# A change to a kernel

A Trainium2 kernel in raw Bass. Each change is traced through the code before it is run; then its result is given, and at the end why.

## The inputs

From the reference program:

~~~python
D_MODEL = 1024
BATCH = 1
SEQ = 256
DEPTH = 2
DEC_BATCH = 8
DEC_SEQ = 1
PAST_LEN = 256
PAGE_SIZE = 128
D_MIX = D_MODEL
HEAD_DIM = 64
GROUP_W = D_MIX // 4
C_A = GROUP_W
CONV_A_W = 31
H_B = GROUP_W // HEAD_DIM
DV_B = HEAD_DIM
DK_B = HEAD_DIM // 2
GLA_RANK = 16
GLA_TAU = 16.0
GLA_CHUNK = 64
C_C = GROUP_W
CONV_C_W = 3
H_D = GROUP_W // HEAD_DIM
DH_D = HEAD_DIM
Q_BLOCK = 128
FORGET_BIAS_INIT = 3.0
D_FF = ((8 * D_MODEL // 3 + 127) // 128) * 128
EPS = 1e-6
NEG_INF = -1e30
OFF_A = 0
N_A = 2 * C_A
OFF_B = OFF_A + N_A
N_B = 2 * H_B * DK_B + 2 * H_B * DV_B + GLA_RANK
OFF_C = OFF_B + N_B
N_C = 3 * C_C
OFF_D = OFF_C + N_C
N_D = 3 * H_D * DH_D + H_D
N_IN = OFF_D + N_D
kernel_name = 'hymba_style_conformer_gla_shortconv_fox_decoder_step'
F32 = jnp.float32
~~~

The reference program's inputs, by name, type and shape:

~~~text
x_prompt: float32 [1, 256, 1024]
x_sample: float32 [8, 1, 1024]
state_conv_a: float32 [2, 8, 30, 256]
state_gla: float32 [2, 8, 4, 32, 64]
state_conv_c: float32 [2, 8, 2, 256]
cache_k: float32 [2, 20, 128, 4, 64]
cache_v: float32 [2, 20, 128, 4, 64]
cache_logf: float32 [2, 20, 128, 4]
page_table: int32 [8, 2]
ffn1_pre_g: float32 [2, 1024]
ffn1_post_g: float32 [2, 1024]
ffn1_w_gate: float32 [2, 1024, 2816]
ffn1_w_up: float32 [2, 1024, 2816]
ffn1_w_down: float32 [2, 2816, 1024]
mix_pre_g: float32 [2, 1024]
mix_post_g: float32 [2, 1024]
w_in: float32 [2, 1024, 2836]
w_out: float32 [2, 1024, 1024]
a_conv_w: float32 [2, 31, 256]
a_conv_b: float32 [2, 256]
a_ln_g: float32 [2, 256]
a_ln_b: float32 [2, 256]
b_gate_w2: float32 [2, 16, 128]
b_gate_b: float32 [2, 128]
b_out_norm_g: float32 [2, 256]
c_conv_w: float32 [2, 3, 256]
d_forget_b: float32 [2, 4]
ffn2_pre_g: float32 [2, 1024]
ffn2_post_g: float32 [2, 1024]
ffn2_w_gate: float32 [2, 1024, 2816]
ffn2_w_up: float32 [2, 1024, 2816]
ffn2_w_down: float32 [2, 2816, 1024]
~~~

## The kernel

This version passes the check below. Parts that the changes do not touch are left out, as marked.

~~~python
from contextlib import ExitStack
import concourse.bass as bass
from concourse import mybir
F32 = mybir.dt.float32
F32R = mybir.dt.float32r
I32 = mybir.dt.int32
ALU = mybir.AluOpType
ACT = mybir.ActivationFunctionType
AX = mybir.AxisListType
P = 128
L = 2
D = 1024
TP, TD = 256, 8
NT = TP + TD
KD = D // P
FF = 2816
KF = FF // P
NPOOL, PAGE, NPAGES = 20, 128, 2
EPS = 1e-6
LN_HALF = -0.6931471805599453
TAPS_A, TAPS_C = 31, 3
H = 4
# ... lines 23 to 29 stand in the diff
ORDER = list(PHASES)
# ... lines 31 to 34 left out
PAR = {}
# ... lines 36 to 38 left out
    PAR[_n] = _at
    _at += _w
NPAR = _at
# ... lines 42 to 59 stand in the diff
    with ExitStack() as ctx:
        def sb(name, shape, dt=F32, scope=ctx):
            return scope.enter_context(nc.sbuf_tensor(name, shape, dt))
# ... lines 63 to 66 left out
        ymix = yg
# ... lines 68 to 71 left out
        par = sb("par", [P, NPAR])
        gain0 = sb("gain0", [P, KD])
        con = sb("con", [P, NCON])
        biases = sb("biases", [P, 3])
        rs_y = sb("rs_y", [P, NT])
        rs_h = sb("rs_h", [P, NT])
        ln_t = sb("ln_t", [P, NT])
        y_acc = sb("y_acc", [P, NT])
        h_acc = sb("h_acc", [P, NT])
# ... lines 81 to 90 left out
        proj = sb("proj", [P, 24, NT])
# ... lines 92 to 96 left out
        o_rs = lvf[:, 2 * NT:4 * NT].rearrange("p (a b) -> p a b", a=2)
# ... lines 98 to 101 left out
            scores = sb("scores", [P, 512], F32, scope)
# ... lines 103 to 108 stand in the diff
        kdt = sb("kdt", [P, 2, P])
        state = sb("state", [P, H, H * DV])
        v_diag = state[:, :, :].rearrange("p a (b v) -> p (a b) v", v=DV)
        st_tmp = sb("st_tmp", [P, TD, DV])
        sg = sb("sg", [P, 2, NT])
        a_pad = sb("a_pad", [P, 2, TAPS_A - 1 + TP])
# ... lines 115 to 122 left out
        a_dec = sb("a_dec", [P, 2, TD, TAPS_A])
# ... lines 124 to 129 left out
        d_all = sb("d_all", [P, 2, TP])
# ... lines 131 to 141 stand in the diff
        ub += [quad[:, h * 512:(h + 1) * 512] for h in range(2)]
        mb = [quad[:, h * 512:(h + 1) * 512] for h in range(2, 4)]
        mb += [ctx.enter_context(nc.psum_tensor(f"mb{i}", [P, 512], F32)) for i in range(6, 8)]
        NORM = mb[3][:, 0:NT]
        fox_bank = (mb[0], mb[1], ub[2], ub[3])
        S = {n: ctx.enter_context(nc.semaphore(n)) for n in per}
# ... lines 148 to 152 left out
        def sig(name, times=1, n=1):
            tally[name] = tally.get(name, 0) + n * times
            return S[name], n
        def at(l, name, k):
            assert not isinstance(k, int) or k + INIT.get(name, 0) > 0, (name, k)
            return S[name], l * per[name] + k + INIT.get(name, 0)
        def const(name, cols, part=P):
            return con[0:part, CON[name]:CON[name] + cols]
        ident, ones, blk = const("ident", P), const("ones", P), const("blk", P)
# ... lines 162 to 205 left out
        def multiply_unit(eng, out, slot, x_hi, x_lo, tiles, k0, first, last, reps, ready=None):
# ... lines 207 to 325 left out
        def _(pe):
# ... lines 327 to 366 left out
            def after(l, **counts):
                pe.wait_ge(setup, 16 * 3)
                for name, k in counts.items():
                    pe.wait_ge(*at(l, name, k))
            def rows(i):
                return slice(CH * i, CH * (i + 1))
            def gla_level(l, i):
                if i == 0:
                    after(l, b_qs=1)
                    k_in, q_in = proj[:, BK, :], proj[:, BQ, :]
                else:
                    after(l, b_kt=i, b_qbl=i)
                    k_in, q_in = lv[:, 4 + i % 2, :], q_lv[:, i % 2, :]
                if i >= 1:
                    after(l, b_msk=i)
                for c in range(4):
                    for h in range(H):
                        r, col = slice(DK * h, DK * (h + 1)), h * 512 + c // 2 * CH
                        mm = pe.matmul(quad[rows(c % 2), col:col + CH], k_in[r, c * CH:(c + 1) * CH], q_in[r, c * CH:(c + 1) * CH],
                                       start=True, stop=True)
                mm.then_inc(*sig("b_sc"))
            def transposes(bank, src, name):
                for g in range(2):
                    for j in range(2):
                        mm = pe.transpose(bank[:, (2 * g + j) * P:(2 * g + j + 1) * P], src[:, j, g * P:(g + 1) * P], ident)
                mm.then_inc(*sig(name))
# ... lines 393 to 404 stand in the diff
                after(l, b_vt=1, b_kdt=1, b_msk=7)
                for c in range(4):
                    mm = pe.matmul(ub[2 + c % 2][:, (c // 2) * TP:(c // 2 + 1) * TP], kdt[rows(c % 2), c // 2, :], vtok[rows(c % 2), c // 2, :],
                                   start=True, stop=True)
                mm.then_inc(*sig("b_kv"))
            def gla_outputs(l):
                after(l, b_S=3, b_kvd=1, b_msk=7, b_qe=1)
                for c in (1, 0, 3, 2):
                    for j in range(2):
# ... lines 414 to 416 left out
                        for i in range(2):
                            h = 2 * j + i
# ... lines 419 to 456 stand in the diff
                for h in range(H):
                    out = mb[2][rows(h % 2), h // 2 * TP:(h // 2 + 1) * TP]
                    pe.matmul(out, vtok[:, 0, h * DV:(h + 1) * DV], smT[:, h, 0:TP], start=True, stop=False)
                    mm = pe.matmul(out[:, P:TP], vtok[:, 1, h * DV:(h + 1) * DV], smT[:, h, TP:3 * P], start=False, stop=True)
                mm.then_inc(*sig("d_o"))
            def decode_scores(l, u):
                after(l, d_qd=4, keys_in=256, b_kdt=1)
                for j in range(2):
                    for v in range(4):
                        at_q = (j * TD + 4 * u + v) * 32
                        mm = pe.matmul(mb[3][32 * v:32 * v + 32, 0:TP], qd[:, at_q:at_q + 32],
                                       pages[:, (4 * u + v) * NPAGES:(4 * u + v + 1) * NPAGES, j * P:(j + 1) * P],
                                       start=u == 0 and j == 0, stop=u == 1 and j == 1)
                mm.then_inc(*sig("d_dsc"))
# ... lines 471 to 490 left out
            def decode_gather(l):
                after(l, d_dall=1)
                for j in range(2):
                    for u in range(2):
# ... lines 495 to 516 stand in the diff
                if n == 19:
                    fox_scores(l, 2)
                    fox_scores(l, 3)
# ... lines 520 to 537 stand in the diff
                multiply_first(pe, l, "in", hg_hi, hg_lo, ub, IN_WIDTH, "hg_ready", 0)
                pe.wait_ge(*at(l, "h_acc", 9))
                pe.matmul(NORM, ones, h_acc[:, :], start=True, stop=True).then_inc(*sig("h_sum"))
                for n in range(GROUP, 24):
                    pe.wait_ge(S["split_done"], l * UNITS + PHASES["in"][0] + n + 1 + RING)
                    if n >= 4:
                        pe.wait_ge(*at(l, "proj", {4: 1, 5: 2}.get(n, n - 1)))
# ... lines 545 to 551 stand in the diff
                    if n >= 4:
# ... lines 553 to 560 left out
        def _(act):
# ... lines 562 to 617 left out
            def after(l, **counts):
                for name, k in counts.items():
                    act.wait_ge(*at(l, name, k))
# ... lines 621 to 628 left out
            def level_decays(l, i):
                after(l, b_D=2 * i if i < 7 else 13)
                if i >= 3:
# ... lines 632 to 638 stand in the diff
                    after(l, proj=2)
                    softplus(l, lft[:, :], proj[0:H, FG, :], par[0:H, PAR["bf"]:PAR["bf"] + 1], "d_sp")
# ... lines 641 to 659 stand in the diff
                    act.activation(kdt[:, :, :].rearrange("p a b -> p (a b)"), mb[3][:, 0:TP], ACT.Copy).then_inc(*sig("b_kdt"))
                if n == 14:
# ... lines 662 to 664 left out
                    for j in range(2):
                        for i in range(2):
# ... lines 667 to 673 stand in the diff
                        act.activation(o[:, :, :, c, :].rearrange("p j g t -> p g j t"), mb[c][:, 0:TP].rearrange("p (g j t) -> p g j t", g=2, j=2),
# ... lines 675 to 681 stand in the diff
                    after(l, d_vT=1)
                    act.activation(vtok[:, :, :].rearrange("p a b -> p (a b)"), mb[2][:, :], ACT.Copy).then_inc(*sig("d_vt"))
                if n == 19:
                    after(l, d_dmx=1)
                    act.activation(sd[:, :], sd[:, :], ACT.Exp, bias=dstat[:, 1:2], accum_out=dstat[:, 2:3]).then_inc(*sig("d_dex"))
# ... lines 687 to 728 stand in the diff
# ... lines 729 to 732 left out
                def outp(i, n, reps, lead):
                    round_unit(act, lead, reps)
                    if n == 0:
# ... lines 736 to 742 stand in the diff
# ... lines 743 to 758 left out
        def _(dve):
# ... lines 760 to 797 left out
            def after(l, **counts):
                for name, k in counts.items():
                    dve.wait_ge(*at(l, name, k))
# ... lines 801 to 804 left out
            def level_exponents(l, i):
                if i >= 3:
                    after(l, b_E=i - 2)
                out = lv[:, i % 2, :]
                if i == 7:
                    b, out = (t.rearrange("p (n m) -> p n m", m=CH) for t in (bc[:, 0:TP], out))
                    dve.tensor_tensor(out, b[:, :, CH - 1:CH].to_broadcast([P, TP // CH, CH]), b, ALU.subtract).then_inc(*sig("b_D"))
                    return
                m = LEVELS[i]
                b, out = (t.rearrange("p (n two m) -> p n two m", two=2, m=m) for t in (bc[:, 0:TP], out))
                mid = b[:, :, 0, m - 1:m].to_broadcast([P, TP // (2 * m), m])
                dve.tensor_tensor(out[:, :, 0, :], mid, b[:, :, 0, :], ALU.subtract).then_inc(*sig("b_D"))
                dve.tensor_tensor(out[:, :, 1, :], b[:, :, 1, :], mid, ALU.subtract).then_inc(*sig("b_D"))
            def level_keys(l, i):
                after(l, b_E=i, proj=4)
                if i >= 3:
                    after(l, b_sc=i - 1, b_msk=i - 2)
                dve.tensor_tensor(lv[:, 4 + i % 2, :], proj[:, BK, 0:TP], lv[:, 2 + i % 2, :], ALU.mult).then_inc(*sig("b_kt"))
            def level_mask(l, i):
                if i == 0:
                    after(l, b_sc=1)
                found = quad[:, :].rearrange("p (h x) -> p h x", h=H)[:, :, 0:P].rearrange("p h (g t) -> p g h t", g=2)
                out = scores[:, :].rearrange("p (g h t) -> p g h t", g=2, h=H)
                mask = const("lvm", 7 * CH)[:, i * CH:(i + 1) * CH].unsqueeze(1).unsqueeze(1).to_broadcast([P, 2, H, CH])
                if i == 0:
# ... lines 830 to 847 stand in the diff
                    dve.tensor_tensor_scan(bc[:, 0:TP], const("rst", TP), la[:, 0:TP], 0.0, ALU.mult, ALU.add).then_inc(*sig("b_bc"))
# ... lines 849 to 852 left out
                if n == 8:
                    after(l, d_sp=3, proj=2)
                    log_sigmoid(l, lf[:, :], proj[0:H, FG, :], par[0:H, PAR["bf"]:PAR["bf"] + 1], lft[:, :], "d_lf")
                    after(l, d_lf=2)
# ... lines 857 to 871 stand in the diff
                                          const("hv", H * DV).unsqueeze(1).to_broadcast([P, 2, H * DV]), ALU.mult).then_inc(*sig("b_kvm"))
                    after(l, b_kvm=2)
                    for c in range(1, 4):
                        if c > 1:
                            after(l, b_S=c - 1)
                        dve.scalar_tensor_tensor(state[:, c, :], state[:, c - 1, :], eb[:, (c + 1) * CH - 1:(c + 1) * CH], state[:, c, :],
# ... lines 878 to 888 stand in the diff
# ... lines 889 to 892 left out
                if n == 16:
                    after(l, past=PAST, lfn_in=128)
                    dve.tensor_tensor_scan(tail[:, :], const("ones", TP), lfp[:, :], 0.0, ALU.mult, ALU.add).then_inc(*sig("d_ct"))
                    after(l, d_ct=1)
# ... lines 897 to 908 stand in the diff
# ... lines 909 to 918 left out
                if n == 19:
# ... lines 920 to 922 left out
# ... lines 923 to 941 stand in the diff
                    for b, part in ((0, slice(0, P)), (1, slice(P, 3 * P))):
                        dve.tensor_tensor(sm[:, :, part], sm[:, :, part],
                                          stats[:, 2, b * H:(b + 1) * H].unsqueeze(2).to_broadcast([P, H, P * (b + 1)]), ALU.mult).then_inc(*sig("d_pn"))
                if n == 22:
                    after(l, d_dpn=1, proj=18)
# ... lines 947 to 964 stand in the diff
                    dve.memset(z[:, 0:2], 0.0).then_inc(*sig("c_z1"))
                    dve.tensor_tensor(z[:, 2:], proj[:, CC + 3, 0:TP], proj[:, CX + 3, 0:TP], ALU.mult).then_inc(*sig("c_z1"))
# ... lines 967 to 979 left out
            def rest_mixed(l, first):
                for k in (first, first + 1):
                    dve.wait_ge(*at(l, "ym_hi", k + 1))
                    dve.tensor_tensor(ym_lo[:, k, :], ymix[:, k, :], ym_hi[:, k, :].bitcast(F32), ALU.subtract)\
                       .then_inc(*sig("ym_ready"))
# ... lines 985 to 987 left out
            def mixer(l):
# ... lines 989 to 991 left out
                    dve.tensor_tensor(proj[0:m, n, :], unit_bank(n)[0:m, 0:NT], rs_h[0:m, :], ALU.mult).then_inc(*sig("proj"))
                def inp(i, s, reps, lead):
# ... lines 994 to 1000 stand in the diff
                    mix(l, s)
# ... lines 1002 to 1008 stand in the diff
            dve.memset(biases[:, 0:1], EPS).then_inc(started, 1)
            dve.memset(biases[:, 1:2], LN_HALF).then_inc(started, 1)
# ... lines 1011 to 1026 left out
        def _(pool):
            def output_squares(l, q):
                pool.wait_ge(*at(l, "y_sum", q))
                pool.tensor_tensor(y_acc[:, :], con[:, 0:NT], con[:, 0:NT], ALU.subtract).then_inc(*sig("y_acc"))
# ... lines 1031 to 1033 left out
                    pool.tensor_tensor(y_acc[:, :], y_acc[:, :], y_sq[:, n % 2, :], ALU.add).then_inc(*sig("y_acc"))
            def input_squares(l, q):
                pool.wait_ge(*at(l, "h_sum", q + 1))
                pool.tensor_tensor(h_acc[:, :], con[:, 0:NT], con[:, 0:NT], ALU.subtract).then_inc(*sig("h_acc"))
# ... lines 1038 to 1040 left out
                    pool.tensor_tensor(h_acc[:, :], h_acc[:, :], h_sq[:, k % 2, :], ALU.add).then_inc(*sig("h_acc"))
# ... lines 1042 to 1062 left out
            def after(l, **counts):
                for name, k in counts.items():
                    pool.wait_ge(*at(l, name, k))
            def mix(l, n):
                if n == 0:
                    pool.wait_ge(setup, 16 * 3)
                    pool.wait_ge(S["unit_done"], l * UNITS + PHASES["in"][0] + RING)
# ... lines 1070 to 1091 stand in the diff
                        pool.tensor_tensor(v_diag[:, j * TD:(j + 1) * TD, :], proj[:, BV + j, TP:NT].unsqueeze(2).to_broadcast([P, TD, DV]),
                                           const("lvm", CH).unsqueeze(1).to_broadcast([P, TD, CH]), ALU.mult).then_inc(*sig("b_vx"))
                    pool.tensor_tensor(st[:, :, :], st[:, :, :], eb[:, TP:NT].unsqueeze(2).to_broadcast([P, TD, DV]), ALU.mult).then_inc(*sig("b_sde"))
                    after(l, b_sg=1)
                    pool.tensor_tensor(sg[:, :, :], sg[:, :, :], proj[:, BG:BG + 2, :], ALU.mult).then_inc(*sig("b_gs"))
# ... lines 1097 to 1125 stand in the diff
                after(l, proj=21, b_y=1)
# ... lines 1127 to 1149 left out
            for k in range(KD):
                pool.wait_ge(S["h_sq"], k + 1)
                pool.wait_ge(S["h_acc"], k + 1)
# ... lines 1153 to 1159 stand in the diff
                feed_forward(l, 2)
# ... lines 1161 to 1184 left out
    sb = r["sb"].reshape(L, H, DK, TD, DV).transpose(0, 3, 1, 2, 4)
# ... lines 1186 to 1193 left out
PERS = {
# ... lines 1195 to 1199 left out
    7, "d_sp": 3, "a_sg": 1, "b_sg": 1, "b_vt": 1, "b_kdt": 1, "d_qm": 2, "b_og": 3, "b_osq": 1,
# ... lines 1201 to 1211 stand in the diff
    import numpy as np
    return np.ascontiguousarray(a.reshape(L, k, P, n, P).transpose(0, 3, 2, 1, 4)).reshape(L * n, P, k * P)
def kernel(**inputs):
# ... lines 1215 to 1232 left out
    at = {ALR: off_b + 768, FG: off_d + 768, BQ: off_b, BK: off_b + 128, AV: 0, AV + 1: 128, AG: 256, AG + 1: 384,
          BG: off_b + 512, BG + 1: off_b + 640, BV: off_b + 256, BV + 1: off_b + 384}
# ... lines 1235 to 1244 left out
    par = np.zeros((P, L, NPAR), f32)
# ... lines 1246 to 1254 left out
    put("acb", tiles(g["a_conv_b"]))
# ... lines 1256 to 1265 left out
    def const(name, x):
        con[0:x.shape[0], CON[name]:CON[name] + x.shape[1]] = x
# ... lines 1268 to 1279 left out
    const("hvt", np.concatenate([2 * j + p[:, None] // DV == p[None, :] // DK for j in range(2)], 1).astype(f32))
# ... lines 1281 to 1286 stand in the diff
    x = np.concatenate([g["x_prompt"].reshape(TP, D), g["x_sample"].reshape(TD, D)])
# ... lines 1288 to 1295 left out
~~~

## The check

Each version is built for the chip and then run in the instruction-level simulator with its race detector on. The run must end, and the outputs must be finite and agree with the reference within bounds. A version can fail by a data race, a semaphore race, a deadlock, NaN or inf, wrong values, a read of memory that it has not written, or a refusal by the build. The simulator fills memory that was never written with NaN and refuses most reads of bytes that still belong to an earlier tile. The race detector takes semaphore waits and drains, with what follows from them, as order. Queue order serves between TensorE's matmuls and transposes, except in the row-tile case below; on another engine it does not order a compute instruction's write after an earlier compute instruction's read, whatever the distance. It also counts as data races, when nothing orders them, two engines on one PSUM bank and 32-partition quadrant, reads included; two matmuls from different row tiles of one tiling mode into one bank and quadrant; and two Pool instructions in which different Q7 cores both read or both write the same 16 partitions, the cores being counted from each operand's start partition. A wait on an engine's compute instruction covers its earlier compute instructions. Most reads of SBUF or PSUM bytes last written under another tensor's name are refused, padding included.

## Change 1, to the kernel above

~~~diff
--- before.py
+++ after.py
@@ -23,7 +23,7 @@
 DK, DV, CH = 32, 64, 64
 GLA_TAU = 16.0
 COLS = KD * P
-ALR, FG, BQ, BK, AV, AG, BG, BV, DQ, DKK, DVV, CB, CC, CX = 0, 1, 2, 3, 4, 6, 8, 10, 12, 14, 16, 18, 19, 20
+ALR, FG, BQ, BK, AG, BG, AV, BV, DQ, DKK, DVV, CB, CC, CX = 0, 1, 2, 3, 4, 6, 8, 10, 12, 14, 16, 18, 19, 20
 IN_WIDTH = [16, 4] + [P] * 22
 RING = 4
 PHASES = {"gu0": (0, 44), "dn0": (44, 24), "in": (68, 24), "out": (92, 8), "gu1": (100, 44), "dn1": (144, 24)}
@@ -42,18 +42,16 @@
 CON = {}
 _at = 0
 for _n, _w in (("ident", 128), ("ones", TP), ("blk", 128), ("tri", 3 * P), ("lvm", 7 * CH), ("rst", TP),
-               ("hv", H * DV), ("hvt", 2 * P), ("sel", H * P), ("heads", 2 * P), ("dec", TD), ("own", 2 * H)):
+               ("hv", H * DV), ("hvt", 2 * P), ("sel", H * P), ("heads", 2 * P), ("dec", TD), ("eye", 32), ("own", 2 * H)):
     CON[_n] = _at
     _at += _w
 NCON = _at
 LEVELS = [0, 32, 16, 8, 4, 2, 1]
-YB, YC, YD, YA = 0, 2, 4, 6
+YB, YA, YC, YD = 0, 2, 4, 6
 PATTERN = {"gu0": 4, "dn0": 12, "in": 24, "out": 8, "gu1": 4, "dn1": 12}
 PAST = 16 * (3 + TD * NPAGES)
-A_DVE = 20
 STORES = 12
 WARM = 8
-TAPS = {n: ((n - 12) * A_DVE // 8, (n - 11) * A_DVE // 8) for n in range(12, 20)}
 INIT = {"split_done": RING, "unit_done": RING, "gu_read": 4, "y_scaled": 2, "silu_ready": 2, "act_ready": 2, "act_lo": 2,
         "hg_hi": 8, "h_sq": 8, "h_acc": 9, "hg_ready": 8, "y_acc": 1, "y_sum": 1, "stored": 3}
 def decoder_kernel(nc, ins, outs, per, tally):
@@ -103,6 +101,8 @@
         sm = sb("sm", [P, H, 3 * P])
         smT = sb("smT", [P, H, 3 * P])
         smT_flat = smT[:, :, :].rearrange("p a b -> p (a b)")
+        cw = proj[:, DVV:24, :].rearrange("p a b -> p (a b)")[:, 0:2 * TAPS_A * 32].rearrange("p (c t m) -> p c t m", c=2, t=TAPS_A)
+        c_part = sb("c_part", [P, 4, 2 * TP])
         a_prod = smT_flat[:, 0:2 * TD * TAPS_A].rearrange("p (c b t) -> p c b t", c=2, b=TD)
         lft = ln_t[0:H, :]
         vtok = sb("vtok", [P, 2, TP])
@@ -131,11 +131,10 @@
         pages = sb("pages", [P, 16, TP])
         table = sb("table", [1, TD * NPAGES], I32)
         z_pad = lvf[:, 2 * NT:2 * NT + 2 * (TP + 2)].rearrange("p (a b) -> p a b", a=2)
-        a_part, a_term = (y_acc, h_acc), (rs_y, ln_t)
         la, bc = z_t[:, 0, :], z_t[:, 1, :]
         soft, eb = h_sq[:, 0, :], h_sq[:, 1, :]
         a_rs = h_sq[:, 0, :]
-        a_sqr = sg
+        a_sqr = c_part[:, 0:2, 0:NT]
         lf, cf = y_sq[0:H, 0, :], y_sq[0:H, 1, :]
         ub = [ctx.enter_context(nc.psum_tensor(f"ub{i}", [P, 512], F32)) for i in range(2)]
         quad = ctx.enter_context(nc.psum_tensor("quad", [P, H * 512], F32))
@@ -393,12 +392,12 @@
             def gla_tokens(l):
                 after(l, proj=12)
                 transposes(mb[2], proj[:, BV:BV + 2, :], "b_vT")
-                after(l, b_kt=7)
+                after(l, b_kt=7, a_in=1, a_cw=1, b_msk=7)
                 for g in range(2):
                     mm = pe.transpose(mb[3][:, g * P:(g + 1) * P], lv[:, 5, g * P:(g + 1) * P], ident)
                 mm.then_inc(*sig("b_kdT"))
             def gla_updates(l):
-                after(l, b_vx=2, b_msk=7)
+                after(l, b_vx=2, a_ev=4)
                 for j in range(2):
                     mm = pe.matmul(mb[0][:, :], const("hvt", P * 2)[:, j * P:(j + 1) * P], v_diag[:, j * TD:(j + 1) * TD, :], start=j == 0, stop=j == 1)
                 mm.then_inc(*sig("b_vb"))
@@ -419,38 +418,53 @@
                             mm = pe.matmul(out[rows(i), :], vtok[rows(c % 2), c // 2, h * DV:(h + 1) * DV],
                                            scores[rows(c % 2), (c // 2 * H + h) * CH:(c // 2 * H + h + 1) * CH], start=c == 0, stop=True)
                 mm.then_inc(*sig("b_o"))
-                after(l, b_prod=1)
+                after(l, b_prod=1, a_all=2)
                 for b in range(TD):
                     for i in range(2):
                         mm = pe.matmul(mb[2][rows(i), 2 * b:2 * b + 2], st_tmp[:, b, :], const("hv", H * DV)[:, i * DV::2 * DV], start=True, stop=True)
                 mm.then_inc(*sig("b_od"))
             def gla_norm(l):
-                after(l, b_osq=1, d_sm=2)
+                after(l, b_osq=1)
                 for j in range(2):
                     mm = pe.matmul(mb[j][:, 0:NT], blk, o_sq[:, j, :], start=True, stop=True)
                 mm.then_inc(*sig("b_gn"))
+            def conv_taps(l):
+                for c in range(2):
+                    for step in range(8):
+                        for q in range(4):
+                            for j in range(4):
+                                t, r = 4 * step + j, slice(32 * q, 32 * q + 32)
+                                if t < TAPS_A:
+                                    mm = pe.matmul(quad[32 * j:32 * j + 32, 512 * q + TP * c:512 * q + TP * (c + 1)], cw[r, c, t, :], a_pad[r, c, t:t + TP],
+                                                   start=step == 0, stop=t + 4 >= TAPS_A)
+                mm.then_inc(*sig("a_conv"))
+            def conv_join(l):
+                after(l, a_ev=4, b_vt=1)
+                for q in range(4):
+                    mm = pe.matmul(mb[2][32 * q:32 * q + 32, :], const("eye", 32), c_part[:, q, :], start=True, stop=True)
+                mm.then_inc(*sig("a_join"))
             def conv_sum(l):
-                after(l, a_all=2, a_db=1, d_sm=4)
+                after(l, a_all=2, a_db=1, b_kvm=2)
                 for c in range(2):
                     mm = pe.matmul(ub[2][:, 0:NT], ones, ymix[:, YA + c, :], start=c == 0, stop=c == 1)
                 mm.then_inc(*sig("a_sum"))
             def conv_var(l):
-                after(l, a_sq=1)
+                after(l, a_sq=1, b_kvm=2)
                 for c in range(2):
                     mm = pe.matmul(ub[3][:, 0:NT], ones, a_sqr[:, c, :], start=c == 0, stop=c == 1)
                 mm.then_inc(*sig("a_var"))
             def fox_scores(l, h):
-                after(l, d_qm=2, d_cf=2, proj=16, b_og=3)
+                after(l, d_qm=2, d_cf=2, proj=16, b_rs=2, a_cen=2)
+                if h == 3:
+                    after(l, a_rsd=1)
                 for out, q0, n in ((fox_bank[h][:, 0:P], 0, P), (fox_bank[h][:, P:3 * P], P, TP)):
                     pe.matmul(out, qm[:, h, q0:q0 + P], proj[:, DKK + h // 2, 0:n], start=True, stop=False)
                     mm = pe.matmul(out, const("sel", H * P, H)[:, h * P:(h + 1) * P], cf[:, 0:n], start=False, stop=True)
                 mm.then_inc(*sig("d_sc"))
             def fox_transposes(l, h):
-                after(l, d_pn=2, b_rs=2)
-                if h >= 2:
-                    after(l, d_pt=h - 1)
+                after(l, d_pn=2)
                 for i in range(3):
-                    mm = pe.transpose(mb[h % 2][:, i * P:(i + 1) * P], sm[:, h, i * P:(i + 1) * P], ident)
+                    mm = pe.transpose(fox_bank[h][:, i * P:(i + 1) * P], sm[:, h, i * P:(i + 1) * P], ident)
                 mm.then_inc(*sig("d_pT"))
             def fox_outputs(l):
                 after(l, d_pt=4, d_vt=1, d_dt=1)
@@ -495,22 +509,27 @@
                         mm = pe.matmul(mb[3][:, TD * j:TD * (j + 1)], d_all[:, u, j * P:(j + 1) * P], const("dec", TD), start=u == 0, stop=u == 1)
                 mm.then_inc(*sig("d_dg"))
             def mix(l, n):
-                if n == 4:
+                if n == 3:
                     after(l, proj=1)
                     pe.matmul(mb[2][:, 0:NT], par[0:16, PAR["wa2"]:PAR["wa2"] + P], proj[0:16, ALR, :], start=True, stop=True).then_inc(*sig("b_z"))
-                if 6 <= n <= 12:
-                    gla_level(l, n - 6)
+                if 5 <= n <= 11:
+                    gla_level(l, n - 5)
+                if n == 12:
+                    gla_tokens(l)
+                    conv_taps(l)
                 if n == 13:
-                    gla_tokens(l)
-                if n == 14:
+                    conv_join(l)
                     gla_updates(l)
                     decode_scores(l, 0)
+                if n == 14:
+                    decode_scores(l, 1)
                 if n == 15:
-                    decode_scores(l, 1)
-                if n == 16:
+                    conv_sum(l)
                     gla_outputs(l)
                 if n == 17:
                     decode_new(l)
+                    conv_var(l)
+                    gla_norm(l)
                 if n == 18:
                     fox_scores(l, 0)
                     fox_scores(l, 1)
@@ -520,18 +539,15 @@
                     after(l, proj=18, b_og=3)
                     transposes(mb[2], proj[:, DVV:DVV + 2, :], "d_vT")
                 if n == 20:
-                    gla_norm(l)
                     decode_back(l)
                 if n == 21:
                     decode_spread(l)
                     decode_outputs(l, 0)
-                    conv_sum(l)
                 if n == 22:
                     decode_outputs(l, 1)
                     for h in range(H):
                         fox_transposes(l, h)
                 if n == 23:
-                    conv_var(l)
                     fox_outputs(l)
                     decode_gather(l)
             def mixer(l):
@@ -545,7 +561,7 @@
                     multiply_unit(pe, unit_bank(n)[:, 0:NT], n % RING, hg_hi, hg_lo, KD, 0, True, True, 1)
                     mix(l, n)
                 pe.wait_ge(*at(l, "proj", 24))
-                pe.wait_ge(*at(l, "a_cen", 2))
+                pe.wait_ge(*at(l, "d_pt", 4))
                 multiply_first(pe, l, "out", ym_hi, ym_lo, ub, [P] * GROUP, "ym_ready", 0)
                 for n in range(GROUP, KD):
                     pe.wait_ge(S["split_done"], l * UNITS + PHASES["out"][0] + n + 1 + RING)
@@ -632,7 +648,7 @@
                     after(l, b_kt=i - 2, b_qbl=i - 2)
                 act.activation(lv[:, 2 + i % 2, :], lv[:, i % 2, :], ACT.Exp, scale=1 / GLA_TAU).then_inc(*sig("b_E"))
             def mix(l, n):
-                if n == 5:
+                if n == 4:
                     after(l, b_z=1)
                     softplus(l, soft[:, :], mb[2][:, 0:NT], par[:, PAR["ba"]:PAR["ba"] + 1], "b_sp")
                 if n == 8:
@@ -641,19 +657,22 @@
                 if n == 4:
                     after(l, proj=3)
                     act.activation(proj[:, BQ, :], proj[:, BQ, :], ACT.Copy, scale=DK ** -0.5).then_inc(*sig("b_qs"))
-                if n == 6:
+                if n == 5:
                     after(l, b_bc=2)
                     act.activation(eb[:, :], bc[:, :], ACT.Exp, scale=1 / GLA_TAU).then_inc(*sig("b_eb"))
                     level_decays(l, 1)
-                if 7 <= n <= 12:
-                    level_decays(l, n - 5)
-                if n == 10:
+                if 6 <= n <= 11:
+                    level_decays(l, n - 4)
+                if n == 8:
                     act.preload_act_table(ACT.Sigmoid)
-                    after(l, proj=10)
+                    after(l, proj=8)
                     act.activation(proj[:, AG:AG + 2, :], proj[:, AG:AG + 2, :], ACT.Sigmoid).then_inc(*sig("a_sg"))
                     act.activation(sg[:, :, :], proj[:, BG:BG + 2, :], ACT.Sigmoid).then_inc(*sig("b_sg"))
                     act.preload_act_table_set("natural_log_exp_and_others")
-                if n == 14:
+                if n == 13:
+                    after(l, a_conv=1)
+                    for q in range(4):
+                        act.activation(c_part[:, q, :], quad[:, 512 * q:512 * (q + 1)], ACT.Copy).then_inc(*sig("a_ev"))
                     after(l, b_vT=1)
                     act.activation(vtok[:, :, :].rearrange("p a b -> p (a b)"), mb[2][:, :], ACT.Copy).then_inc(*sig("b_vt"))
                     after(l, b_kdT=1)
@@ -667,7 +686,12 @@
                             spots = qd[:, 258 * j + i:258 * j + i + 264].rearrange("p (u x) -> p u x", u=2)[:, :, 0:128:32]
                             act.activation(spots[rows(i)], proj[rows(i), DQ + j, TP:NT].rearrange("p (u v) -> p u v", u=2), ACT.Copy)\
                                .then_inc(*sig("d_qd"))
-                if n == 17:
+                if n == 14:
+                    after(l, a_join=1)
+                    for c in range(2):
+                        act.activation(ymix[:, YA + c, 0:TP], mb[2][:, c * TP:(c + 1) * TP], ACT.Identity,
+                                       bias=par[:, PAR["acb"] + c:PAR["acb"] + c + 1]).then_inc(*sig("a_all"))
+                if n == 16:
                     after(l, b_o=1)
                     o = ymix[:, YB:YB + 2, 0:TP].rearrange("p j (g c t) -> p j g c t", g=2, c=2)
                     for c in range(2):
@@ -675,7 +699,21 @@
                                        ACT.Copy).then_inc(*sig("b_og"))
                     after(l, b_od=1)
                     act.activation(ymix[:, YB:YB + 2, TP:NT], mb[2][:, 0:16].rearrange("p (b j) -> p j b", j=2), ACT.Copy).then_inc(*sig("b_og"))
+                if n == 17:
+                    after(l, a_cen=2)
+                    act.activation(a_sqr, ymix[:, YA:YA + 2, :], ACT.Square).then_inc(*sig("a_sq"))
                 if n == 18:
+                    after(l, b_gn=1)
+                    for j in range(2):
+                        act.activation(o_rs[:, j, :], mb[j][:, 0:NT], ACT.Ln, bias=biases[:, 0:1], scale=1.0 / DV).then_inc(*sig("b_rs"))
+                    after(l, a_var=1)
+                    act.activation(a_rs[:, :], ub[3][:, 0:NT], ACT.Ln, bias=biases[:, 0:1], scale=1.0 / 256).then_inc(*sig("a_rsd"))
+                    for j in range(2):
+                        after(l, b_rs=j + 1)
+                        act.activation(o_rs[:, j, :], o_rs[:, j, :], ACT.Exp, scale=-0.5).then_inc(*sig("b_rs"))
+                    after(l, a_rsd=1)
+                    act.activation(a_rs[:, :], a_rs[:, :], ACT.Exp, scale=-0.5).then_inc(*sig("a_rsd"))
+                if n == 17:
                     after(l, b_og=3)
                     act.activation(o_sq[:, :, :], ymix[:, YB:YB + 2, :], ACT.Square).then_inc(*sig("b_osq"))
                 if n == 20:
@@ -687,42 +725,32 @@
                 if n == 21:
                     after(l, d_dpT=1)
                     act.activation(ptd[:, :, :].rearrange("p g r -> p (g r)"), mb[3][:, 0:TP], ACT.Copy).then_inc(*sig("d_ptd"))
-                    after(l, b_gn=1)
-                    for j in range(2):
-                        act.activation(o_rs[:, j, :], mb[j][:, 0:NT], ACT.Ln, bias=biases[:, 0:1], scale=1.0 / DV).then_inc(*sig("b_rs"))
-                    for j in range(2):
-                        after(l, b_rs=j + 1)
-                        act.activation(o_rs[:, j, :], o_rs[:, j, :], ACT.Exp, scale=-0.5).then_inc(*sig("b_rs"))
                     after(l, d_mx=2)
                     for h in range(H):
                         for b, part in ((0, slice(0, P)), (1, slice(P, 3 * P))):
                             act.activation(sm[:, h, part], sm[:, h, part], ACT.Exp, bias=stats[:, 0, b * H + h:b * H + h + 1],
                                            accum_out=stats[:, 1, b * H + h:b * H + h + 1]).then_inc(*sig("d_ex"))
-                if n == 22:
-                    round_mixed(l, YB)
-                    after(l, a_cen=2, b_t=2)
-                    act.activation(a_sqr[:, :, :], ymix[:, YA:YA + 2, :], ACT.Square).then_inc(*sig("a_sq"))
-                    for h in range(H):
-                        probabilities(l, h)
-                if n == 23:
-                    after(l, a_var=1)
-                    act.activation(a_rs[:, :], ub[3][:, 0:NT], ACT.Ln, bias=biases[:, 0:1], scale=1.0 / 256).then_inc(*sig("a_rsd"))
-                    after(l, a_rsd=1)
-                    act.activation(a_rs[:, :], a_rs[:, :], ACT.Exp, scale=-0.5).then_inc(*sig("a_rsd"))
+                if n == 21:
                     act.preload_act_table(ACT.Silu)
-                    after(l, d_o=1)
-                    act.activation(ymix[:, YD:YD + 2, 0:TP], mb[2][:, :].rearrange("p (a b) -> p a b", a=2), ACT.Copy).then_inc(*sig("d_y"))
                     after(l, a_nrm=1)
                     for c in range(2):
                         act.activation(ymix[:, YA + c, :], ymix[:, YA + c, :], ACT.Silu, scale=par[:, PAR["alg"] + c:PAR["alg"] + c + 1],
                                        bias=par[:, PAR["alb"] + c:PAR["alb"] + c + 1]).then_inc(*sig("a_y"))
+                if n == 22:
+                    round_mixed(l, YB)
+                    for h in range(H):
+                        probabilities(l, h)
+                if n == 23:
+                    round_mixed(l, YA)
+                    after(l, d_o=1)
+                    act.activation(ymix[:, YD:YD + 2, 0:TP], mb[2][:, :].rearrange("p (a b) -> p a b", a=2), ACT.Copy).then_inc(*sig("d_y"))
             def round_mixed(l, first):
                 after(l, **{YB: dict(b_y=1), YA: dict(a_y=2), YD: dict(d_y=1, d_dy=1), YC: dict(c_y=1, c_y1=1)}[first])
                 for k in (first, first + 1):
                     act.activation(ym_hi[:, k, :], ymix[:, k, :], ACT.Copy).then_inc(*sig("ym_hi"))
             def probabilities(l, h):
                 after(l, d_pT=h + 1)
-                act.activation(smT[:, h, :], mb[h % 2][:, 0:3 * P], ACT.Copy).then_inc(*sig("d_pt"))
+                act.activation(smT[:, h, :], fox_bank[h][:, 0:3 * P], ACT.Copy).then_inc(*sig("d_pt"))
             def mixer(l):
                 def inp(i, s, reps, lead):
                     round_unit(act, lead, reps)
@@ -736,7 +764,7 @@
                         act.preload_act_table_set("natural_log_exp_and_others")
                     act.wait_ge(S["unit_done"], l * UNITS + PHASES["out"][0] + n + 1 + RING)
                     output_tile(l, 1, n, ub[n % 4], n % 2, reps)
-                for first in range(2, KD, 2):
+                for first in (YC, YD):
                     round_mixed(l, first)
                 steps(act, "out", l, outp, 8)
                 boundary(l, 1)
@@ -830,18 +858,8 @@
                     dve.tensor_tensor(out, found, mask, ALU.mult).then_inc(*sig("b_msk"))
                 else:
                     dve.copy_predicated(out, mask.bitcast(I32), found).then_inc(*sig("b_msk"))
-            def conv_taps(l, first, last):
-                for t in range(first, last):
-                    for c in range(2):
-                        k = 2 * t + c
-                        y, x, w = ymix[:, YA + c, 0:TP], a_pad[:, c, t:t + TP], par[:, PAR["acw"] + c * TAPS_A + t:PAR["acw"] + c * TAPS_A + t + 1]
-                        if t == 0:
-                            dve.tensor_scalar(y, x, w, par[:, PAR["acb"] + c:PAR["acb"] + c + 1], ALU.mult, ALU.add).then_inc(*sig("a_tap"))
-                        else:
-                            after(l, a_tap=k - 1)
-                            dve.scalar_tensor_tensor(y, x, w, y, ALU.mult, ALU.add).then_inc(*sig("a_tap"))
             def mix(l, n):
-                if n == 5:
+                if n == 4:
                     after(l, b_z=1, b_sp=3)
                     log_sigmoid(l, la[:, :], mb[2][:, 0:NT], par[:, PAR["ba"]:PAR["ba"] + 1], soft[:, :], "b_la")
                     after(l, b_la=2)
@@ -857,15 +875,19 @@
                     dve.tensor_tensor_scan(cf[:, 0:TP], const("ones", TP, H), lf[:, 0:TP], 0.0, ALU.mult, ALU.add).then_inc(*sig("d_cf"))
                     after(l, d_cf=1)
                     dve.tensor_scalar(cf[:, 0:TP], cf[:, 0:TP], -8.0, None, ALU.mult).then_inc(*sig("d_cf"))
+                if 5 <= n <= 11:
+                    if n <= 9:
+                        level_exponents(l, n - 2)
+                    level_keys(l, n - 4)
                 if 6 <= n <= 12:
-                    if n <= 10:
-                        level_exponents(l, n - 3)
-                    level_keys(l, n - 5)
-                if 7 <= n <= 13:
-                    level_mask(l, n - 7)
-                if n == 12:
-                    after(l, a_in=2)
-                if n == 15:
+                    level_mask(l, n - 6)
+                if n == 13:
+                    after(l, a_dp=2)
+                    dve.tensor_reduce(ymix[:, YA:YA + 2, TP:NT], a_prod[:, :, :, :], AX.X, ALU.add).then_inc(*sig("a_dr"))
+                    after(l, a_dr=1)
+                    dve.tensor_tensor(ymix[:, YA:YA + 2, TP:NT], ymix[:, YA:YA + 2, TP:NT],
+                                      par[:, PAR["acb"]:PAR["acb"] + 2].unsqueeze(2).to_broadcast([P, 2, TD]), ALU.add).then_inc(*sig("a_db"))
+                if n == 14:
                     after(l, b_kv=1, b_vb=1)
                     for c in range(2):
                         dve.tensor_tensor(state[:, c::2, :], ub[2 + c][:, :].rearrange("p (g v) -> p g v", g=2),
@@ -878,11 +900,11 @@
                                                  ALU.mult, ALU.add).then_inc(*sig("b_S"))
                     dve.tensor_tensor(st_tmp[:, :, :], mb[0][:, :].rearrange("p (b v) -> p b v", v=DV),
                                       proj[:, BK, TP:NT].unsqueeze(2).to_broadcast([P, TD, DV]), ALU.mult).then_inc(*sig("b_kvd"))
-                if n == 16:
+                if n == 15:
                     after(l, b_sd=1)
                     dve.tensor_tensor(st_tmp[:, :, :], st[:, :, :], proj[:, BQ, TP:NT].unsqueeze(2).to_broadcast([P, TD, DV]), ALU.mult)\
                        .then_inc(*sig("b_prod"))
-                if n == 17:
+                if n == 16:
                     after(l, proj=16)
                     dve.wait_ge(zeroed, 1)
                     spots = pm[:, :].rearrange("p (v x u j i) -> p x i j u v", v=4, x=4, u=2, j=2)
@@ -897,12 +919,11 @@
                     dve.tensor_tensor(dstat[:, 0:1], tail[:, TP - 1:TP], lfn[:, :], ALU.add).then_inc(*sig("d_ct"))
                     after(l, d_ct=2)
                     dve.tensor_scalar(tail[:, :], tail[:, :], -1.0, dstat[:, 0:1], ALU.mult, ALU.add).then_inc(*sig("d_ct"))
-                if n == 18:
-                    after(l, a_dp=2)
-                    dve.tensor_reduce(ymix[:, YA:YA + 2, TP:NT], a_prod[:, :, :, :], AX.X, ALU.add).then_inc(*sig("a_dr"))
-                    after(l, a_dr=1)
-                    dve.tensor_tensor(ymix[:, YA:YA + 2, TP:NT], ymix[:, YA:YA + 2, TP:NT],
-                                      par[:, PAR["acb"]:PAR["acb"] + 2].unsqueeze(2).to_broadcast([P, 2, TD]), ALU.add).then_inc(*sig("a_db"))
+                if n == 16:
+                    after(l, a_sum=1, a_all=2, a_db=1)
+                    for c in range(2):
+                        dve.scalar_tensor_tensor(ymix[:, YA + c, :], ub[2][:, 0:NT], -1.0 / 256, ymix[:, YA + c, :], ALU.mult, ALU.add)\
+                           .then_inc(*sig("a_cen"))
                 if n in (19, 20):
                     for h in (2 * (n - 19), 2 * (n - 19) + 1):
                         biased(l, h)
@@ -923,19 +944,18 @@
                     dve.tensor_scalar(sd[:, :], sd[:, :], dstat[:, 3:4], None, ALU.mult).then_inc(*sig("d_dp"))
                     after(l, d_dp=1)
                     dve.tensor_scalar(p_new[:, :], const("dec", TD), sd[:, TP:TP + 1], None, ALU.mult).then_inc(*sig("d_dp"))
-                if n in TAPS:
-                    conv_taps(l, *TAPS[n])
-                if n == 20:
-                    after(l, a_tap=2 * A_DVE, a_ptap=2 * (TAPS_A - A_DVE))
-                    for c in range(2):
-                        dve.tensor_tensor(ymix[:, YA + c, 0:TP], ymix[:, YA + c, 0:TP], a_part[c][:, 0:TP], ALU.add).then_inc(*sig("a_all"))
-                if n == 21:
+                if n == 19:
+                    after(l, a_rsd=2)
+                    dve.tensor_tensor(ymix[:, YA:YA + 2, :], ymix[:, YA:YA + 2, :], a_rs[:, :].unsqueeze(1).to_broadcast([P, 2, NT]), ALU.mult)\
+                       .then_inc(*sig("a_nrm"))
+                if n == 19:
                     after(l, b_rs=4, b_gs=1)
                     for j in range(2):
                         dve.scalar_tensor_tensor(o_rs[:, j, :], sg[:, j, :], par[:, PAR["bng"] + j:PAR["bng"] + j + 1], o_rs[:, j, :],
                                                  ALU.mult, ALU.mult).then_inc(*sig("b_t"))
                     after(l, b_t=2)
                     dve.tensor_tensor(ymix[:, YB:YB + 2, :], ymix[:, YB:YB + 2, :], o_rs[:, :, :], ALU.mult).then_inc(*sig("b_y"))
+                if n == 21:
                     after(l, d_ex=8)
                     dve.reciprocal(stats[:, 2, :], stats[:, 1, :]).then_inc(*sig("d_ri"))
                     after(l, d_ri=1)
@@ -947,18 +967,12 @@
                     dve.tensor_tensor(d_tmp[:, :].rearrange("p (j b) -> p j b", j=2), mb[2][:, 0:2 * TD].rearrange("p (j b) -> p j b", j=2),
                                       proj[:, DVV:DVV + 2, TP:NT], ALU.mult).then_inc(*sig("d_dt"))
                     rest_mixed(l, YB)
-                    after(l, a_sum=1)
-                    for c in range(2):
-                        dve.scalar_tensor_tensor(ymix[:, YA + c, :], ub[2][:, 0:NT], -1.0 / 256, ymix[:, YA + c, :], ALU.mult, ALU.add)\
-                           .then_inc(*sig("a_cen"))
                 if n == 23:
+                    rest_mixed(l, YA)
                     after(l, d_dpv=2)
                     dve.tensor_tensor(d_all[:, :, :].rearrange("p u (h v) -> p (u h) v", v=DV), mb[3][:, :].rearrange("p (a v) -> p a v", v=DV),
                                       const("own", 2 * H).unsqueeze(2).to_broadcast([P, 2 * H, DV]), ALU.mult).then_inc(*sig("d_dall"))
                 if n == 24:
-                    after(l, a_rsd=2)
-                    dve.tensor_tensor(ymix[:, YA:YA + 2, :], ymix[:, YA:YA + 2, :], a_rs[:, :].unsqueeze(1).to_broadcast([P, 2, NT]), ALU.mult)\
-                       .then_inc(*sig("a_nrm"))
                     z, y = z_pad[:, 1, :], ymix[:, YC + 1, :]
                     w = [par[:, PAR["ccw"] + TAPS_C + t:PAR["ccw"] + TAPS_C + t + 1] for t in range(TAPS_C)]
                     after(l, proj=24, b_y=1)
@@ -994,7 +1008,7 @@
                     rest_unit(dve, lead, reps)
                     if s == 1:
                         dve.wait_ge(*at(l, "rh_ready", 4))
-                    if s == 13:
+                    if s == 12:
                         after(l, b_sc=7, b_msk=6)
                     if s >= 1:
                         evacuate(s - 1)
@@ -1002,7 +1016,7 @@
                 steps(dve, "in", l, inp, 24)
                 evacuate(23)
                 mix(l, 24)
-                for first in range(2, KD, 2):
+                for first in (YC, YD):
                     rest_mixed(l, first)
                 steps(dve, "out", l, lambda i, s, reps, lead: rest_unit(dve, lead, reps), 8)
                 boundary(l, 1)
@@ -1070,22 +1084,30 @@
                     after(l, stored=0)
                     zero = con[:, 0:2 * (TAPS_A - 1)].rearrange("p (a b) -> p a b", a=2)
                     pool.tensor_tensor(a_pad[:, :, 0:TAPS_A - 1], zero, zero, ALU.subtract).then_inc(*sig("a_z"))
+                    pool.tensor_tensor(cw[:, :, :, :].rearrange("p c t m -> p (c t) m"), const("eye", 32).unsqueeze(1).to_broadcast([P, 2 * TAPS_A, 32]),
+                                       par[:, PAR["acw"]:PAR["acw"] + 2 * TAPS_A].unsqueeze(2).to_broadcast([P, 2 * TAPS_A, 32]), ALU.mult).then_inc(*sig("a_cw"))
                     zero = con[:, 0:H * NT].rearrange("p (a b) -> p a b", a=H)
                     pool.tensor_tensor(qm[:, :, :], zero, zero, ALU.subtract).then_inc(*sig("d_qz"))
                 if n == 4:
                     after(l, b_qs=1, b_eb=1)
                     pool.tensor_tensor(qe[:, :], proj[:, BQ, 0:TP], eb[:, 0:TP], ALU.mult).then_inc(*sig("b_qe"))
-                if 6 <= n <= 11:
-                    i = n - 5
+                if 5 <= n <= 10:
+                    i = n - 4
                     after(l, b_E=i)
                     if i >= 3:
                         after(l, b_sc=i - 1)
                     pool.tensor_tensor(q_lv[:, i % 2, :], proj[:, BQ, 0:TP], lv[:, 2 + i % 2, :], ALU.mult).then_inc(*sig("b_qbl"))
                 if n == 10:
-                    after(l, a_sg=1, past=PAST)
+                    after(l, a_sg=1, past=PAST, proj=10)
                     pool.tensor_tensor(a_pad[:, :, TAPS_A - 1:], proj[:, AV:AV + 2, 0:TP], proj[:, AG:AG + 2, 0:TP], ALU.mult).then_inc(*sig("a_in"))
                     pool.tensor_tensor(a_dec[:, :, :, TAPS_A - 1], proj[:, AV:AV + 2, TP:NT], proj[:, AG:AG + 2, TP:NT], ALU.mult)\
                         .then_inc(*sig("a_in"))
+                if n == 11:
+                    after(l, a_in=2)
+                    for c in range(2):
+                        pool.tensor_tensor(a_prod[:, c, :, :], a_dec[:, c, :, :],
+                                           par[:, PAR["acw"] + c * TAPS_A:PAR["acw"] + (c + 1) * TAPS_A].unsqueeze(1).to_broadcast([P, TD, TAPS_A]),
+                                           ALU.mult).then_inc(*sig("a_dp"))
                 if n == 12:
                     after(l, proj=12, b_eb=1)
                     for j in range(2):
@@ -1097,29 +1119,6 @@
                 if n == 14:
                     after(l, b_kvd=1, b_sde=1)
                     pool.tensor_tensor(st[:, :, :], st[:, :, :], st_tmp[:, :, :], ALU.add).then_inc(*sig("b_sd"))
-                    after(l, a_in=2)
-                    for c in range(2):
-                        pool.tensor_tensor(a_prod[:, c, :, :], a_dec[:, c, :, :],
-                                           par[:, PAR["acw"] + c * TAPS_A:PAR["acw"] + (c + 1) * TAPS_A].unsqueeze(1).to_broadcast([P, TD, TAPS_A]),
-                                           ALU.mult).then_inc(*sig("a_dp"))
-                if n in (13, 15, 17):
-                    first = A_DVE + (n - 13) // 2 * (TAPS_A - A_DVE) // 3
-                    for t in range(first, A_DVE + ((n - 13) // 2 + 1) * (TAPS_A - A_DVE) // 3):
-                        done = 2 * (t - A_DVE)
-                        for c in range(2):
-                            x = a_pad[:, c, t:t + TP]
-                            w = par[:, PAR["acw"] + c * TAPS_A + t:PAR["acw"] + c * TAPS_A + t + 1].to_broadcast([P, TP])
-                            if t == A_DVE:
-                                if c == 0:
-                                    after(l, a_in=2, h_sum=2)
-                                pool.tensor_tensor(a_part[c][:, 0:TP], x, w, ALU.mult).then_inc(*sig("a_ptap"))
-                                continue
-                            after(l, a_ptap=done - 1 + c)
-                            pool.tensor_tensor(a_term[c][:, 0:TP], x, w, ALU.mult).then_inc(*sig("a_pmul"))
-                        if t > A_DVE:
-                            for c in range(2):
-                                after(l, a_pmul=done - 1 + c)
-                                pool.tensor_tensor(a_part[c][:, 0:TP], a_part[c][:, 0:TP], a_term[c][:, 0:TP], ALU.add).then_inc(*sig("a_ptap"))
                 if n == 24:
                     short_conv(l)
             def short_conv(l):
@@ -1153,7 +1152,7 @@
                 pool.tensor_tensor(h_acc[:, :], h_acc[:, :], h_sq[:, k % 2, :], ALU.add).then_inc(S["h_acc"], 1)
             with pool.Fori(0, L) as l:
                 feed_forward(l, 0)
-                for n in (0, 4, 6, 7, 8, 9, 10, 11, 12, 13, 14, 15, 17, 24):
+                for n in (0, 4, 5, 6, 7, 8, 9, 10, 11, 12, 14, 24):
                     mix(l, n)
                 output_squares(l, 1)
                 input_squares(l, 1)
@@ -1201,11 +1200,11 @@
     "d_dex": 1, "d_vt": 1, "d_ptd": 1, "b_rs": 4, "d_ex": 8, "ym_hi": 8, "a_sq": 1, "d_pt": 4, "a_rsd": 2,
     "d_y": 1, "a_y": 2, "split_done": 168, "par_ready": 1, "gu_read": 88, "z_ready": 24, "h_ready": 24,
     "hg_ready": 24, "proj": 24, "b_la": 2, "b_bc": 2, "b_D": 13, "b_kt": 7, "b_msk": 7, "d_lf": 2, "d_cf": 2,
-    "a_tap": 40, "b_kvm": 2, "b_S": 3, "b_kvd": 1, "b_prod": 1, "d_ct": 3, "a_dr": 1, "a_db": 1,
+    "a_cw": 1, "a_conv": 1, "a_ev": 4, "a_join": 1, "b_kvm": 2, "b_S": 3, "b_kvd": 1, "b_prod": 1, "d_ct": 3, "a_dr": 1, "a_db": 1,
     "d_ds": 2, "d_dmx": 1, "d_sm": 4, "d_dri": 1, "d_dp": 2, "d_mx": 2, "a_all": 2, "b_t": 2, "b_y": 1, "d_ri":
     1, "d_pn": 2, "ym_ready": 8, "a_cen": 2, "a_nrm": 1, "c_z1": 3, "c_t1": 6, "c_y1": 1, "d_dt": 1, "d_dy": 1,
     "act_ready": 44, "act_lo": 44, "y_acc": 24, "h_acc": 27, "a_z": 1, "d_qz": 1, "b_qe": 1,
-    "b_qbl": 6, "a_in": 2, "b_vx": 2, "b_sde": 1, "b_gs": 1, "a_ptap": 22, "a_pmul": 20, "b_sd": 1, "a_dp": 2,
+    "b_qbl": 6, "a_in": 2, "b_vx": 2, "b_sde": 1, "b_gs": 1, "b_sd": 1, "a_dp": 2,
     "d_pm": 2, "c_z": 3, "c_t": 8, "c_y": 1
 }
 def packed(a, k, n):
@@ -1281,6 +1280,7 @@
     r = p[:, None]
     used, head, u, seq = r % 32 < 2 * H, r % H, r // H % 2, r // H % 2 * 4 + r // 32
     const("heads", (used & (head == np.arange(2 * P)[None, :] // DV)).astype(f32))
+    const("eye", (p[:, None] % 32 == np.arange(32)[None, :]).astype(f32))
     const("dec", (used & (seq == np.arange(TD)[None, :])).astype(f32))
     const("own", (used & (u * H + head == np.arange(2 * H)[None, :])).astype(f32))
     a["con"] = con
~~~

### Trace

1. Hunks in order.
- Tile indices permute: AG=4, BG=6, AV=8, BV=10.
- `con` gains "eye" (32 columns), and YB, YA, YC, YD become 0, 2, 4, 6. A_DVE and TAPS go.
- `cw` is a view of `proj[:, 16:24]`. `c_part` is a new [P,4,512] tensor, and `a_sqr` becomes a view of it.
- PE: new `conv_taps` (quad) and `conv_join` (mb[2]). Levels start at n=5, GLA tokens move to 12 and updates to 13. Conv sum is at 15, conv variance and norm at 17. Fox transposes use `fox_bank`.
- ACT and DVE follow: one step earlier, `a_ev`, `a_all`, and earlier rs, nrm and SiLU.
- Pool: builds `cw` at n=0, makes `a_prod` at 11, loses its taps. The semaphore table and host "eye" follow.

2. Does PE `mix(l, 3)` run? The loop is `for n in range(GROUP, 24)`, and GROUP is not printed. The inner `if n >= 4` would be idle for GROUP=4. DVE `inp` waits at s=1 for `rh_ready`, which needs NORM, issued after GROUP units. That suggests GROUP is small. The value itself is left out.

3. Level 0 now runs at PE n=5. It writes all four quad banks and reads `proj[:, BK]` (BK=3). Unit 3 sits in ub[3], quad bank 1. The explicit waits give only `{5: 2}` and `b_qs=1`, and the latter comes after ACT's `proj=3`. Is DVE's evacuation of unit 3 (proj=4) unordered? PE also waits `split_done` at l*168+68+5+1+4. INIT adds exactly RING=4 before the loop and a layer adds 168, one a unit, so the wait for unit 5 meets DVE's rest of unit 5 in step 5. DVE step 4 ran `evacuate(3)` before that, and a wait on an engine's compute instruction covers its earlier compute ones. The increment is taken to sit in `rest_unit`, whose body is left out. On these counts proj=4 is ordered.

4. Levels and masks. DVE n=6 runs mask 0 behind `b_sc=1`. At n=7, keys(3) waits `b_sc=2` and mask 1 needs 2. At n=11, keys(7) waits 6 and mask 5 needs 6. At n=12, mask 6 needs 7, and `if s == 12` waits `b_sc=7`. All seven masks are covered.
 ACT decays run i=2..7 for n=6..11, and Pool q levels i=1..6 for n=5..10. DVE exponents 3..7 run for n=5..9. The counts match b_E, b_qbl=6 and b_kt=7.

5. Moved projection reads: ACT sigmoid of tiles 4..7 waits `proj=8`. Pool reads AV=8,9 after `proj=10`, and BV=10,11 after `proj=12`. Each limit covers its last tile.

6. `cw` size: 2*31*32=1984 floats against 8*264=2112. The Pool product has shapes [P,62,32] on both sides in SBUF, legal for it. `a_cw=1` orders the PE read. Who overwrites it? `evacuate(16)` at s=17 follows PE unit 16, issued after mix 12, and MATMULs complete in program order. In layer 1, `stored=0` and the dn0 `unit_done` wait precede the write, after the previous mixer was consumed. It is the same tensor name.
 Is par of this layer loaded at Pool n=0? The load is left out; `par_ready` stands beside `split_done`, ahead of `gu_read` in DVE's list, which points to the gu phase. No printed line shows it late.

7. `conv_taps`: r=32q is the row tile and the output goes to bank q, partitions 32j. Would two row tiles meet in one bank? q=0 uses bank 0 only, q=3 bank 3 only, so no. First trip: c=0, step 0, t=0..3, all start=True in separate quadrants. Last trip: step 7 gives t=28,29,30, t=31 is skipped, and j=3 stops at t=27 since 27+4=31.
 Does c=1's start wipe c=0's bits? The Trainium skill's PSUM page says `first_mm` clears bits over the bank and quadrants but not data, and c=0 has finished. Its values stay. Columns 0..511 of all quadrants are written, so `a_ev` reads nothing stale.
 Quad writes follow `b_msk=7`; a_pad's whole width follows `a_in=1`, since Pool signals after `a_z`.

8. `conv_join`: eye[p,m] is one where p%32==m. Output 32q+m sums c_part[32j+m, q, :] over j, the channel's four partial sums. The reading `mb[2][:, c*TP:(c+1)*TP]` matches c_part's column order. K=128, M=32, N=512: one bank. Before it, `b_vt=1` frees mb[2]. `a_all=2` guards the next mb[2] writer, `b_od`. Bias acb is added once.

9. Deadlock at n=13? PE `decode_scores(l, 0)` waits `d_qd=4`, made in ACT mix 14. That needs tile 13 evacuated (DVE step 14) from unit 13, already issued. ACT and DVE step 14 handle unit 14, whose ring slot needs unit 10. ACT mix 13 needs a_conv, b_vT and b_kdT, all from PE mix 12. No cycle. At n=12, PE waits proj=12 and b_msk=7, and DVE step 12 needs only b_sc=7 from PE mix 11. At n=15, a_all is from ACT 14, a_db from DVE 13, b_S from DVE 14, and b_prod from DVE 15 behind Pool 14.

10. PSUM reuse. conv_sum on ub[2] waits `b_kvm=2`, the reader of the kv banks, and `a_cen=2` frees it for fox h=2. conv_var on ub[3] likewise; `a_rsd=1` guards h=3. gla_norm on mb[0], mb[1] follows `b_osq`, after ACT's `b_og` reads; `b_rs=2` guards fox h=0,1. Dropping `d_sm` is sound because the norm now precedes the scores. Fox transposes wait `d_pn=2`, after every biased read, and each has its own bank. "out" waits `d_pt=4` before ub may be reused.

11. ACT and DVE data. `a_sqr` over c_part follows a_cen, hence a_all, hence the join. a_rs over soft is rewritten only after log_sigmoid, whose chain reached b_sc and b_gn. `a_nrm` waits `a_rsd=2`; SiLU waits `a_nrm`. ACT's Exp of sm at n=21 is issued before the Silu preload, and n=22 uses Copy. sg is no longer reused for squares, and b_gs still precedes b_t.

12. ym order is YB(0,1), YA(2,3), then YC(4,5), YD(6,7), so `ym_hi` at k+1 fits. The host's output-weight order is left out; printed host code indexes by names. The Pool list drops 13, 15, 17, which now have no body. a_tap, a_ptap and a_pmul lose both sides, as does the y_acc/h_acc borrowing with its `h_sum=2`.

13. Space: c_part adds 8192 bytes and eye 128. The total cannot be formed, because many tensors are left out.

14. No printed line gives a fault. The riskiest new access is level 0 at n=5, on quad bank 1 and BK, closed by the `split_done` wait of unit 5. Residual risk lies in the unseen `rest_unit`, GROUP, par load and SBUF total. The forecast is a pass.

Verdict before the run: it passes the check (chance of passing: 69 in 100).

### Result

The version failed with a data race.

~~~text
RaceCondition: Single-core race (core 0)
READ(proj) without proper synchronization with prior op WRITE(proj) which is DVE instruction #160, but this READ is only synchronized with DVE instructions through #158.
Prior Instruction I-8305 : DVE TensorTensor wait:S[unit_done]>=R[DVE_tmp_8300] out=[dt.float32@proj_set+792:[[6336, 128], [1, 264]]] in=[dt.float32@quad_set+512:[[2048, 128], [1, 264]], dt.float32@rs_h_set:[[264, 128], [1, 264]]] op=AluOpType.mult  update:S[proj]++1
Current Instruction I-3397 :  PE Matmult wait:S[b_qs]>=R[PE_tmp_3394] out=[dt.float32@quad_set:[[2048, 64], [1, 64]]] in=[dt.float32@proj_set+528:[[6336, 32], [1, 64]], dt.float32@proj_set+792:[[6336, 32], [1, 64]]] start_tensor_calc=True stop_tensor_calc=True tile_size=(32, 64) tile_position=(0, 0) 
~~~

## Trying a fix

The message says that a PE matmul behind `b_qs` reads `proj` from element 792 = 3*264, tile `BK`, while DVE instruction #160, `evacuate(3)`, writes it from quad bank 1; PE is ordered only through #158. `b_qs` comes from ACT behind `proj=3`, one tile short. The line `if 5 <= n <= 11:` set it off: level 0 used to run at n=6, behind `proj` 5 from `n - 1`, but unit 5 waits only for 2. Step 3 raised this and dismissed it through `split_done`; likely `rest_unit` works ahead by `lead`, so that wait precedes `evacuate(3)`. The repair must supply `proj=4` before level 0, for `BK` and for banks 0 and 1, which units 2 and 3 used. `gla_level` is the place, since the unit's own bank needs only 2. The other moved `proj` reads name their last tile.

~~~diff
--- before.py
+++ after.py
@@ -372,5 +372,5 @@
             def gla_level(l, i):
                 if i == 0:
-                    after(l, b_qs=1)
+                    after(l, proj=4, b_qs=1)
                     k_in, q_in = proj[:, BK, :], proj[:, BQ, :]
                 else:
~~~

The fourth `proj` increment belongs to `evacuate(3)`, so the wait orders both the read of `BK` and the reuse of quad bank 1. DVE reaches it in step 4 and needs unit 3 and earlier PE work only, so no cycle appears. No count or space changes. What remains is a second fault behind this one, since the run stopped early in the mixer: the conv taps, the moved norms, or aliases such as `ymix`. Chance of passing: 76 in 100.

The patched version passed the check.

The pass bears out that level 0 lacked this wait; the patched version was not run on a chip. It cures the fault and leaves the rest of the change as it was. An entry `5: 4` in the loop's table would also serve, but would hold unit 5's matmuls too. That "The other moved `proj` reads name their last tile" is false: Pool's `q_lv` product names only `b_E` and `b_sc`, and is ordered through ACT's `b_qs`. What `lead` does was a guess at left-out lines.

## Why change 1 failed

The deciding rule is the check's: a wait on an engine's compute instruction covers its earlier compute instructions, not its later ones. Before the change, the loop wait of n=6 protected level 0.

A chip would be exposed too. The engines are unsynchronized, so PE can read tile `BK` before `evacuate(3)` has written it. By the Trainium skill's PSUM page, a TensorE write beside a VectorE read in one bank and quadrant raises a collision error.

The trace in hindsight. Step 3 asked the right question about BK and `{5: 2}` and counted `b_qs` correctly. It then closed the gap with "The increment is taken to sit in `rest_unit`" and the claim that DVE rests unit 5 in step 5.

The printed call is `rest_unit(dve, lead, reps)`, made with `lead` rather than the step `s`, so the step in which unit 5 is rested was not established. The failing run excludes the assumed order.

The wait table itself argued against it. If the `split_done` wait of unit n implied proj=n-1, the entries `{4: 1, 5: 2}` and `n - 1` would add nothing. Comparing them with the shift from `n - 6` to `n - 5` exposes the lost wait.

Step 14 repeated the error by naming the same wait as the closing one. Its concern over bank 1 was left open for the same reason, and the wait added in the patched version closes both. Step 9 leans on the same unprinted body where it says that ACT and DVE step 14 handle unit 14. The pass shows that no deadlock arose, but not that this count is right.

To carry over. When a block moves to an earlier loop trip, recompute each trip-dependent wait ahead of it at the new index, and match it to the highest tile the block reads and the PSUM banks it writes. Do not let a semaphore for a stage that may run ahead, called with `lead`, stand in for the missing one, unless the code shows that the counted increment comes after the instruction to be ordered.
